# A change to a kernel

A Trainium2 kernel in raw Bass. Each change is traced through the code before it is run; then its result is given, and at the end why.

## The inputs

From the reference program:

~~~python
D_MODEL = 1024
BATCH = 1
SEQ = 1024
DEPTH = 1
DEC_BATCH = 1
DEC_SEQ = 32
PAST_LEN = 1024
CHUNK = 64
Q_BLOCK = 128
HEAD_DIM = 64
FOX_HEADS = 8
DSA_HEADS = 8
DSA_KV_HEADS = 2
IDX_HEADS = 4
IDX_DIM = 64
IDX_TOPK_MAX = 256
ROPE_THETA = 500000.0
ROT_DIM = HEAD_DIM // 4
FOX_WIDTH = FOX_HEADS * HEAD_DIM
DSA_WIDTH = DSA_HEADS * HEAD_DIM
DSA_KV_WIDTH = DSA_KV_HEADS * HEAD_DIM
MIX_WIDTH = FOX_WIDTH + DSA_WIDTH
D_FF = -(-8 * D_MODEL // (3 * 256)) * 256
ALPHA = (2 * DEPTH) ** 0.25
BETA = (8 * DEPTH) ** -0.25
LN_EPS = 1e-5
FORGET_BIAS_INIT = 3.0
IN_SIZES = (FOX_WIDTH, FOX_WIDTH, FOX_WIDTH, FOX_HEADS,
            DSA_WIDTH, DSA_KV_WIDTH, DSA_KV_WIDTH, IDX_HEADS * IDX_DIM, IDX_DIM, IDX_HEADS)
IN_WIDTH = sum(IN_SIZES)
IN_VALUE_PARTS = (2, 6)
kernel_name = "fox_dsa_hybrid_stream_step"
_drawn_inputs = setup_inputs
def setup_inputs(seed: int = 0) -> dict:
    key = jax.random.key(seed)
    ks = jax.random.split(key, 20)
    f32 = jnp.float32
    n = lambda k, s: jax.random.normal(k, s, f32)
    x_prompt = n(ks[0], (BATCH, SEQ, D_MODEL))
    x_sample = n(ks[1], (DEC_BATCH, DEC_SEQ, D_MODEL))
    cache_fox_k = n(ks[2], (DEPTH, DEC_BATCH, PAST_LEN, FOX_HEADS, HEAD_DIM))
    cache_fox_v = n(ks[3], (DEPTH, DEC_BATCH, PAST_LEN, FOX_HEADS, HEAD_DIM)) * BETA
    cache_fox_logf = jax.nn.log_sigmoid(FORGET_BIAS_INIT + n(ks[4], (DEPTH, DEC_BATCH, PAST_LEN, FOX_HEADS)))
    cache_dsa_k = n(ks[5], (DEPTH, DEC_BATCH, PAST_LEN, DSA_KV_HEADS, HEAD_DIM))
    cache_dsa_v = n(ks[6], (DEPTH, DEC_BATCH, PAST_LEN, DSA_KV_HEADS, HEAD_DIM)) * BETA
    cache_idx_k = n(ks[7], (DEPTH, DEC_BATCH, PAST_LEN, IDX_DIM))
    col_scale = jnp.concatenate([jnp.full((sz,), BETA if i in IN_VALUE_PARTS else 1.0, f32)
                                 for i, sz in enumerate(IN_SIZES)])
    w_in = n(ks[8], (DEPTH, D_MODEL, IN_WIDTH)) * D_MODEL ** -0.5 * col_scale
    b_forget = FORGET_BIAS_INIT + 0.5 * n(ks[9], (DEPTH, FOX_HEADS))
    w_out = n(ks[10], (DEPTH, MIX_WIDTH, D_MODEL)) * MIX_WIDTH ** -0.5 * BETA
    ln1_g = 1.0 + 0.05 * n(ks[11], (DEPTH, D_MODEL))
    ln1_b = 0.02 * n(ks[12], (DEPTH, D_MODEL))
    w_gate = n(ks[13], (DEPTH, D_MODEL, D_FF)) * D_MODEL ** -0.5
    w_up = n(ks[14], (DEPTH, D_MODEL, D_FF)) * D_MODEL ** -0.5 * BETA
    w_down = n(ks[15], (DEPTH, D_FF, D_MODEL)) * D_FF ** -0.5 * BETA
    ln2_g = 1.0 + 0.05 * n(ks[16], (DEPTH, D_MODEL))
    ln2_b = 0.02 * n(ks[17], (DEPTH, D_MODEL))
    return {"x_prompt": x_prompt, "x_sample": x_sample,
            "cache_fox_k": cache_fox_k, "cache_fox_v": cache_fox_v, "cache_fox_logf": cache_fox_logf,
            "cache_dsa_k": cache_dsa_k, "cache_dsa_v": cache_dsa_v, "cache_idx_k": cache_idx_k,
            "w_in": w_in, "b_forget": b_forget, "w_out": w_out, "ln1_g": ln1_g, "ln1_b": ln1_b,
            "w_gate": w_gate, "w_up": w_up, "w_down": w_down, "ln2_g": ln2_g, "ln2_b": ln2_b}
def setup_inputs(seed=0):
    import zlib
    import numpy as np
    out = dict(_drawn_inputs(seed))
    spreads = {}
    factors = {'cache_fox_k': 2.694,
     'cache_fox_logf': 8.0,
     'cache_dsa_k': 3.407,
     'cache_idx_k': 3.069,
     'ln1_b': 2.841,
     'ln2_b': 2.88}
    for name, (base, spread) in spreads.items():
        noise = np.random.default_rng([zlib.crc32(name.encode()), seed]).standard_normal(out[name].shape)
        drawn = base * np.exp(spread * noise) if base else spread * noise
        out[name] = __import__('jax').numpy.asarray(drawn.astype(out[name].dtype))
    for name, factor in factors.items():
        out[name] = (out[name] * factor).astype(out[name].dtype)
    return out
~~~

## The kernel

This version passes the check below. Parts that the changes do not touch are left out, as marked.

~~~python
import concourse.bass as bass
from concourse import mybir
F32 = mybir.dt.float32
F32R = mybir.dt.float32r
BF16 = mybir.dt.bfloat16
FP16 = mybir.dt.float16
I32 = mybir.dt.int32
I8 = mybir.dt.int8
I16 = mybir.dt.int16
U16 = mybir.dt.uint16
ALU = mybir.AluOpType
ACT = mybir.ActivationFunctionType
P = 128
D = 1024
KD = D // P
SEQ, NEW, PAST = 1024, 32, 1024
ROWS = SEQ + NEW
# ... lines 18 to 26 left out
D_FF = -(-8 * D // (3 * 256)) * 256
# ... lines 28 to 50 left out
NSEG = len(SEG)
# ... lines 52 to 58 left out
def f32(ap):
    return ap.bitcast(F32)
class Places:
    def __init__(self, nc, start, end):
        self.nc, self.at, self.end = nc, start, end
# ... lines 64 to 71 left out
def build(nc, d):
# ... lines 73 to 101 left out
    c["loaded"] = [nc.alloc_semaphore(f"loaded{i}") for i in range(NT + 1)]
    c["loaded_at"] = [0] * (NT + 1)
    d["down_a"] = nc.dram_tensor("down_a", (7, NB, P, 4 * P), F32, kind="Internal").ap()
    d["down_w"] = nc.dram_tensor("down_w", (4, NB, P, 4 * P), F32, kind="Internal").ap()
    d["kept"] = nc.dram_tensor("kept_rows", (4, P, D), F32, kind="Internal").ap()
# ... lines 107 to 113 stand in the diff
    dsa(nc, d, c)
    c["loaded_at"] = [x + (48, 48, 48, 32, 32, 16, 16, 16, 16)[i] for i, x in enumerate(c["loaded_at"])]
    mix_and_ffn(nc, d, c)
IX = (IDX_H + 1) * HD
# ... lines 118 to 121 left out
          ("fk", [(C_FK, 256)], True), ("fk", [(C_FK + 256, 256)], True),
          ("fq", [(C_FQ, 256)], True), ("fq", [(C_FQ + 256, 256)], True)]
NG = len(GROUPS)
FK = [g[0] for g in GROUPS].index("fk")
# ... lines 126 to 131 stand in the diff
for _g, (_name, _, _tr) in enumerate(GROUPS):
    if _tr:
        UNITS += [(_g, _m, _c) for _m in range(2) for _c in range(NCH)]
    else:
# ... lines 136 to 141 left out
def stack_even(sp, c, c_, to):
    lower, upper, cols = slice(0, HD), slice(HD, P), slice(0, SEQ)
# ... lines 144 to 146 left out
    for part in (lower, upper):
        sp.dma_start(f32(k_hi[part, cols]), f32(c["kT_hi"][lower, c_, cols])).then_inc(c["stacked_even"], 16)
        sp.dma_start(f32(k_lo[part, cols]), f32(c["kT_lo"][lower, c_, cols])).then_inc(c["stacked_even"], 16)
def stack_odd(sp, c, c_):
    lower, upper, cols = slice(0, HD), slice(HD, P), slice(0, SEQ)
    for to, of in (("qT_hi", "qT_lo"), ("kT_hi", "kT_hi"), ("kT_lo", "kT_lo")):
        sp.dma_start(f32(c[to][lower, c_, cols]), f32(c[of][upper, c_, cols])).then_inc(c["stacked_odd"], 16)
def project(nc, d, c):
    from contextlib import ExitStack
    with ExitStack() as ctx:
        def sem(name):
            return ctx.enter_context(nc.semaphore(name))
        tr, rest, end = c["t_region"], c["rest"], c["end"]
        pl = Places(nc, rest, end)
        x_hi = pl("x_hi", [P, KD, ROWS], F32R)
        x_lo = pl("x_lo", [P, KD, ROWS], F32R)
        first = Places(nc, pl.at, pl.at + 4 * KD * 256)
# ... lines 164 to 176 left out
        x_raw = a("x_raw", [P, KD, ROWS], F32)
# ... lines 178 to 187 left out
        w0_raw = b("w0_raw", [P, KD, width(0)], F32)
        w0_hi = b("w0_hi", [P, KD, width(0)], F32R)
        w0_lo = b("w0_lo", [P, KD, width(0)], F32R)
# ... lines 191 to 204 left out
        want = pl("want", [P, NSEG], F32)
# ... lines 206 to 209 left out
        most = pl("most", [P, NSEG], F32)
# ... lines 211 to 215 left out
        pj = ctx.enter_context(nc.psum_tensor("pj", [P, 2, 512], F32))
        pi = ctx.enter_context(nc.psum_tensor("pi", [P, 6 * 512], F32))
        allowed, lowered, offset = (pi[:, c0:c0 + NSEG] for c0 in (1024, 1032, 1040))
        x_loaded, loaded_at = c["loaded"], c["loaded_at"]
        x_hi_done, x_lo_done = sem("x_hi_done"), sem("x_lo_done")
        w0_loaded, w_loaded, w_hi_done, w_lo_done = sem("w0_loaded"), sem("w_loaded"), sem("w_hi_done"), sem("w_lo_done")
# ... lines 222 to 230 left out
        step = sem("step")
# ... lines 232 to 239 left out
        x_rows = d["xT"].rearrange("(k p) n -> k p n", p=P)
# ... lines 241 to 261 left out
        def ranks(j):
# ... lines 263 to 265 left out
            return pi[0:SEG[j][2], at:at + SEG[j][3]]
        def junk(j):
            rows, L = SEG[j][2:]
            if j == NSEG - 1:
                return key_buf[0:rows, :].bitcast(I8)[:, 3072:3072 + L]
            return pi[0:rows, 0:L]
        def marks(i, j):
            at = i * 896
# ... lines 274 to 284 stand in the diff
            return 16 * sum(len(GROUPS[i][1]) for i in range(1, g + 1))
        def stage_value(i):
            return sum({"dkv": 32, "fq": 0}.get(GROUPS[UNITS[STAGED[j]][0]][0], 16)
                       for j in range(i % NSTAGE, i + 1, NSTAGE))
# ... lines 289 to 293 left out
        def ready_in_slot(u):
            k = u - AFTER[0]
            rows = sum(not GROUPS[UNITS[v][0]][2] for v in AFTER)
            return (4 * min(k, rows) + 5 * max(0, k - rows) + 4) // 3
        IDX = [(j, h) for j in range(NSEG) for h in range(IDX_H)]
        last = OF_GROUP[1][IX_GAP]
        BEFORE, BETWEEN = range(last), last
# ... lines 301 to 304 left out
        def _(sp):
            def load_w(g):
                if g >= 2:
                    sp.wait_ge(w_hi_done, g)
                    sp.wait_ge(w_lo_done, g)
                at = 0
                for c0, n in GROUPS[g][1]:
                    sp.dma_start(weights(g)[0][:, :, at:at + n], w_cols[:, :, c0:c0 + n])\
                        .then_inc(w_loaded, 16)
                    at += n
            (c0, n0), (c1, n1) = GROUPS[0][1]
# ... lines 316 to 327 stand in the diff
            for g in range(NG):
                name = GROUPS[g][0]
                if g + 2 < NG:
                    load_w(g + 2)
# ... lines 332 to 384 left out
        def _(act):
            def split_w(g):
# ... lines 387 to 391 left out
                nc.scalar.copy(hi[:, :, 0:n], raw[:, :, 0:n]).then_inc(w_hi_done, 1)
            def copy_out(u):
# ... lines 394 to 420 left out
                nc.scalar.copy(dst, bank(u, rows, n)).then_inc(unit_out, 1)
            def index_hi():
                for t, r0, rows in TILES:
                    act.wait_ge(i_tr, t + 1)
                    src = pi[:, (t % 6) * 512:(t % 6) * 512 + 3 * P].rearrange("p (a r) -> p a r", a=3)
                    nc.scalar.copy(iT_hi[:, :, r0:r0 + rows], src[:, :, 0:rows]).then_inc(i_hi, 1)
            def planes(j):
# ... lines 428 to 430 left out
                nc.scalar.copy(hi_plane(j), halves.bitcast(I16)[:, 1:2 * L:2])
                nc.scalar.copy(lo_plane(j), halves.bitcast(U16)[:, 0:2 * L:2]).then_inc(planes_done, 1)
            def index_relu():
# ... lines 434 to 437 left out
                for n, (j, h) in enumerate(IDX):
# ... lines 439 to 443 left out
                    nc.scalar.activation(relu[n % 2][0:rows, 0:L], pi[0:rows, o:o + L], ACT.Relu)\
                        .then_inc(i_relu, 1)
                    if n in PIECES[PARTS - 1::PARTS]:
                        take(FILLERS[n // PARTS])
# ... lines 448 to 462 stand in the diff
                    split_w(g + 1)
                copy_out(u)
            for u in BEFORE:
# ... lines 466 to 473 left out
            def count(plane, j, bias, into):
# ... lines 475 to 477 left out
                rows, col = SEG[j][2], slice(COL[j], COL[j] + 1)
# ... lines 479 to 511 left out
        def _(pool):
# ... lines 513 to 527 left out
            def split_w(g):
# ... lines 529 to 531 left out
                nc.gpsimd.tensor_tensor(lo[:, :, 0:n], raw[:, :, 0:n], f32(hi[:, :, 0:n]), ALU.subtract)\
                    .then_inc(w_lo_done, 1)
# ... lines 534 to 585 left out
        def _(pe):
            def unit(u, ks=range(KD)):
                g, t, ch = UNITS[u]
                n = width(g)
                _, hi, lo = weights(g)
                if ks[0] == 0:
                    if u and u == OF_GROUP[g][0]:
                        pe.wait_ge(w_lo_done, g + 1)
                    if before_in_bank(u) is not None:
                        pe.wait_ge(unit_out, before_in_bank(u) + 1)
# ... lines 596 to 603 stand in the diff
                        pairs = [(hi[:, k, cols], x_hi[:, k, rows]), (hi[:, k, cols], x_lo[:, k, rows]),
                                 (lo[:, k, cols], x_hi[:, k, rows])]
                    else:
                        _, r0, nr = TILES[t]
                        out = bank(u, nr, n)
                        xh, xl = x_hi[:, k, r0:r0 + nr], x_lo[:, k, r0:r0 + nr]
                        pairs = [(xh, hi[:, k, 0:n]), (xh, lo[:, k, 0:n]), (xl, hi[:, k, 0:n])]
                    for i, (l, r) in enumerate(pairs):
                        mm = nc.tensor.matmul(out, l, r, start=(k == 0 and i == 0), stop=(k == KD - 1 and i == 2))
                if ks[-1] == KD - 1:
                    mm.then_inc(unit_done, 1)
            def index_transposes():
                pe.wait_ge(consts, 5)
                for t, r0, rows in TILES:
# ... lines 618 to 621 left out
                    for a_ in range(3):
                        mm = nc.tensor.transpose(pi[:, o + a_ * P:o + a_ * P + rows],
                                                 ix_row[0:rows, t, a_ * P:(a_ + 1) * P], ident[0:rows, 0:rows])
                    mm.then_inc(i_tr, 1)
            def index_scores():
# ... lines 627 to 629 left out
                for n, (j, h) in enumerate(IDX):
# ... lines 631 to 634 left out
                    part, q = slice(HD * (h % 2), HD * (h % 2) + HD), h // 2
                    if t < NT:
                        qs = slice(t * P, t * P + P)
                        for k0 in range(0, L, 512):
                            ks = slice(k0, min(L, k0 + 512))
                            out = pi[:, o + ks.start:o + ks.stop]
# ... lines 641 to 643 left out
                    else:
                        for k0 in range(0, PAST, 512):
                            nc.tensor.matmul(pi[0:NEW, o + k0:o + k0 + 512], iT_new[part, q, :],
                                             past_ik[part, k0:k0 + 512], start=True, stop=True)
                        mm = nc.tensor.matmul(pi[0:NEW, o + PAST:o + KEYS_S], iT_new[part, q, :],
                                              iT_new[part, 2, :], start=True, stop=True)
# ... lines 650 to 659 stand in the diff
            index_scores()
            for u in AFTER[:-1]:
                unit(u)
            pe.wait_ge(ranked, 1)
            pe.wait_ge(logf_done, 1)
            for t, r0, rows in TILES:
                mm = nc.tensor.transpose(pi[0:FOX_H, r0:r0 + rows], c["logf"][0:rows, t, :], ident[0:rows, 0:rows])
            mm.then_inc(lfT_done, 1)
            unit(AFTER[-1])
            pe.wait_ge(unit_out, AFTER[-2] + 1)
            idle_products(nc, 16, bank(AFTER[-2], P, TC), x_hi[:, 0, 0:P], x_hi[:, 0, 0:TC])
        @block.vector
        def _(dve):
            def key_of(j):
# ... lines 674 to 677 left out
                did(nc.vector.tensor_scalar(k, bits, 31, 2 ** 31 - 1, ALU.arith_shift_right, ALU.bitwise_and))
                settled()
                nc.vector.tensor_tensor(k, k, bits, ALU.bitwise_xor).then_inc(key_done, 1)
            n = [0]
            def did(ins):
                n[0] += 1
# ... lines 684 to 696 stand in the diff
            dve.wait_ge(small_loaded, 48)
            dve.wait_ge(unit_out, OF_GROUP[0][-1] + 1)
            did(nc.vector.tensor_tensor(zf[:, :, :], iwff[:, :, IDX_H:IDX_H + FOX_H],
# ... lines 700 to 703 left out
            for t, r0, rows in TILES:
                dve.wait_ge(i_hi, t + 1)
                src = pi[:, (t % 6) * 512:(t % 6) * 512 + 3 * P].rearrange("p (a r) -> p a r", a=3)
                nc.vector.tensor_tensor(iT_lo[:, :, r0:r0 + rows], src[:, :, 0:rows],
                                        f32(iT_hi[:, :, r0:r0 + rows]), ALU.subtract).then_inc(i_lo, 1)
# ... lines 709 to 712 left out
            nc.vector.scalar_tensor_tensor(c["logf"][:, :, :], zf[:, :, :], 0.0, lz[:, :, :], ALU.min,
                                           ALU.subtract).then_inc(logf_done, 1)
# ... lines 715 to 733 left out
            def count(op, plane, j, against, into=cnt):
                if len(counted) >= 2:
                    dve.wait_ge(step, counted[-2])
                nc.vector.tensor_scalar(marks(len(counted) % 2, j), plane(j), one(j, against), 0.0, op, ALU.add,
                                        accum_out=one(j, into)).then_inc(step, 1)
                n[0] += 1
                counted.append(n[0])
            def reach(p, r, part, last):
                cols = SETS[part]
                dve.wait_ge(act_counted, counts_by(p, r, part))
                dve.wait_ge(step, last)
# ... lines 745 to 750 left out
            def move(p, r, part):
                cols, b = SETS[part], 2.0 ** (BITS - 1 - r)
                dve.wait_ge(step, n[0])
# ... lines 754 to 814 left out
            for j0 in range(0, NSEG, 2):
# ... lines 816 to 820 left out
                for s in range(5):
                    for i, j in enumerate(pair):
                        rows, L = SEG[j][2:]
                        e, r, w = flags(j % 2, j), ranks(j), want[0:rows, j:j + 1]
                        if s == 0:
                            if j >= 2:
                                dve.wait_ge(step, n[0] - 1 - i)
                            did(nc.vector.tensor_scalar(e, side(j), 0.0, None, ALU.is_equal))
                            continue
                        dve.wait_ge(step, n[0] - (len(pair) - 1))
                        if s == 1:
                            if j == 3:
                                dve.wait_ge(w_lo_done, NG)
# ... lines 834 to 849 left out
            nc.vector.tensor_tensor_scan(bias_new[:, :], ones[:, 0:NEW], pi[0:FOX_H, SEQ:ROWS], 0.0, ALU.mult,
                                         ALU.subtract).then_inc(c_done, 1)
# ... lines 852 to 873 left out
        self.batch, self.part, self.at = batch, part, at
        self.items = batch.items[batch.first_item(part):]
        self.cols = slice(at * P, (at + len(self.items)) * P)
# ... lines 877 to 886 left out
        for batch, part in parts:
            self.pieces.append(Piece(batch, part, sum(len(x.items) for x in self.pieces)))
        self.cols = slice(0, sum(len(x.items) for x in self.pieces) * P)
# ... lines 890 to 893 left out
        self.step, self.weighted, self.logits, self.joined = None, [], [], []
def one_by_one(batches):
    return [[(batch, part)] for batch in batches for part in range(len(batch.parts))]
def plan(batches, parts_of_steps, ahead):
# ... lines 898 to 900 left out
        batch.first, batch.last = own[0], own[-1]
# ... lines 902 to 914 left out
    before = list(reversed(batches[0].items))
# ... lines 916 to 920 left out
        it.after = [o for o in items[:n] if o.sample or it.sample or o.small == it.small][-1:]
        if it.sample:
            it.after = items[max(0, n - 2):n]
    did = 0
# ... lines 925 to 952 left out
        after = batches[batch.b + 2]
# ... lines 954 to 970 left out
def attention(nc, ctx, pl, exps, scales, c, tag, batches, parts_of_steps, ahead, source, loads, pe_first, act_first, dve_first, logits, bias,
              sample_values, sample_cols, places, out_sample, sp_beside=None, act_beside=None, pool_beside=None,
              dve_beside=None, pe_between=None, act_between=None, dve_between=None, spread=False, idle=(0, 0, 0)):
    def sem(name):
        return ctx.enter_context(nc.semaphore(f"{tag}_{name}"))
    ident = c["ident"]
    steps, slots, before, items = plan(batches, parts_of_steps, ahead)
# ... lines 978 to 1008 left out
        at = 1024 if it.small else 0
# ... lines 1010 to 1162 left out
    def _(pool):
        scaled = [0]
        def values(g):
            i = groups.index(g)
            if scaled[0]:
                pool.wait_ge(normed, scaled[0])
            if i >= 2:
                pool.wait_ge(pv_done, batches[closes[groups[i - 2]]].last.k + 1)
            v = source(pool, g)
            nc.gpsimd.tensor_copy(v_parts[g % 2][:, :, 0:HD], v).then_inc(v_hi_done, 1)
            pool.wait_ge(v_hi_done, i + 1)
            nc.gpsimd.tensor_tensor(v_parts[g % 2][:, :, HD:2 * HD], v, f32(v_parts[g % 2][:, :, 0:HD]),
                                    ALU.subtract).then_inc(v_lo_done, 1)
# ... lines 1176 to 1195 left out
    def _(dve):
# ... lines 1197 to 1225 left out
        for slot in slots:
            for batch in slot.joined:
                if batch.sample:
                    finish(batch)
                else:
                    dve.wait_ge(tail_done, batch.b + 1)
                    for out, view, _ in places(batch):
                        last = nc.vector.tensor_tensor(out, view(sums(batch)[0:HD, :]), out, ALU.add)
# ... lines 1234 to 1239 left out
            if x and not x.sample:
# ... lines 1241 to 1248 left out
                nc.vector.tensor_tensor(eT_lo[s][:, x.cols], pt[:, x.k % TR_BANKS, x.cols], f32(eT_hi[s][:, x.cols]),
                                        ALU.subtract).then_inc(freed, 1)
            if dve_beside:
                dve_beside(dve, slot, 1)
def fox(nc, d, c):
    from contextlib import ExitStack
    with ExitStack() as ctx:
        def sem(name):
            return ctx.enter_context(nc.semaphore(name))
# ... lines 1258 to 1379 left out
        def dve_first(dve):
# ... lines 1381 to 1385 left out
            for a in range(4):
                for r in range(2):
                    part = slice(r * HD, (r + 1) * HD)
                    col = ((2 * a + r) % 4) * NEW
                    last = nc.vector.tensor_tensor(q_diag[part, a, col:col + NEW], f32(qT_hi[part, a, SEQ:ROWS]),
# ... lines 1391 to 1455 left out
        cols = slice(g * HD, (g + 1) * HD)
# ... lines 1457 to 1461 left out
        _, r0, rows = TILES[t]
        sp.dma_start(c["q_row"][0:rows, t, :], d["dq"][r0:r0 + rows, :]).then_inc(c["loaded"][t], 16)
def dsa(nc, d, c):
    from contextlib import ExitStack
    with ExitStack() as ctx:
        def sem(name):
            return ctx.enter_context(nc.semaphore(name))
# ... lines 1469 to 1494 left out
        q_loaded, loaded_at = c["loaded"], c["loaded_at"]
# ... lines 1496 to 1526 left out
        def transpose_q(pe, n):
            t = Q_ORDER[n]
            rows, q = TILES[t][2], q_bank(n)
            pe.wait_ge(q_loaded[t], loaded_at[t] + 16)
# ... lines 1531 to 1574 left out
        def round_k(act, i):
            x, cols = k_views(i)
            act.wait_ge(k_tr, i + 1)
            nc.scalar.copy(kT_hi[:, 0:2, cols], x).then_inc(k_hi, 1)
# ... lines 1579 to 1599 left out
        def lower_k(dve, i):
            x, cols = k_views(i)
            dve.wait_ge(k_hi, i + 1)
            nc.vector.tensor_tensor(kT_lo[:, 0:2, cols], x, f32(kT_hi[:, 0:2, cols]), ALU.subtract).then_inc(k_lo, 1)
        def lower_q(dve, n):
# ... lines 1605 to 1610 left out
            for r in range(2):
                part, other = slice(r * HD, (r + 1) * HD), slice((1 - r) * HD, (2 - r) * HD)
                if t < NT:
                    last = nc.vector.scalar_tensor_tensor(qT[other, r::2, cols], q[part, :, :], SCALE,
# ... lines 1615 to 1688 left out
        last = batches[2 * NT - 1]
# ... lines 1690 to 1699 left out
        def act_beside(act, slot):
# ... lines 1701 to 1704 left out
            for k in W_ACT.get(n, ()):
                act.wait_ge(w_loaded[k % W_RAW], w_at[k % W_RAW] + 16 * (k // W_RAW + 1))
                nc.scalar.copy(w_hi[:, k, :], w_raw[k % W_RAW][:, :]).then_inc(wo_hi_done, 1)
            if n == M_FIRST:
                act.wait_ge(S["sems"]["pv_done"], batches[NT - 1].last.k + 1)
                act.wait_ge(S["sems"]["normed"], 2 * (both + 1))
                nc.scalar.copy(mT_hi[:, :, :], mT[:, :, first_cols]).then_inc(m_hi, 1)
# ... lines 1712 to 1727 left out
class Norm:
# ... lines 1729 to 1735 left out
        self.step, self.var_done, self.rstd_done = self.signals = signals
# ... lines 1737 to 1740 left out
    def settled(self, dve, ins):
        self.n += 1
        ins.then_inc(self.step, 1)
        dve.wait_ge(self.step, self.step_at())
# ... lines 1745 to 1751 left out
    def half(self, t, h):
        ins = self.nc.vector.bn_stats(self.stats[:, t, 6 * h:6 * h + 6], self.y[:, t, 512 * h:512 * h + 512])
        self.n += 1
        ins.then_inc(self.step, 1)
    def gather(self, dve, t):
        dve.wait_ge(self.step, self.step_at())
# ... lines 1758 to 1783 left out
def mix_out(nc, d, c, sem, pp, t_rows):
# ... lines 1785 to 1805 left out
    py = pp[:, 4:8, :].rearrange("p b n -> p (b n)")
    x_loaded, x_at = c["loaded"][5:7], c["loaded_at"][5:7]
    w_lo_done, m_hi, m_lo = c["wo_lo_done"], c["mT_hi_done"], c["mT_lo_done"]
# ... lines 1809 to 1813 left out
    def sync(sp):
        def load_x(p):
# ... lines 1816 to 1818 left out
            if p == 2:
                sp.wait_ge(x_loaded[0], x_at[0] + 32)
            sp.dma_start(x_row[p % 2][:, :], d["x"][r0:r0 + rows, :]).then_inc(x_loaded[p % 2], 16)
# ... lines 1822 to 1825 left out
        sp.wait_ge(x_loaded[0], x_at[0] + 16)
        sp.dma_start(rows_out[0:NEW, NT, :], d["x"][SEQ:ROWS, :]).then_inc(x_loaded[0], 16)
        for p in range(2, NT):
            load_x(p)
    def tensor(pe, before_last, within_last):
        for p in range(NT):
# ... lines 1832 to 1838 left out
            for half in range(2):
                cols = slice(512 * half, 512 * half + 512)
                out = py[:, 1024 * (p % 2) + 512 * half:1024 * (p % 2) + 512 * half + 512]
                for k in range(KD):
                    if p == 0 and half == 0:
                        pe.wait_ge(w_lo_done, k + 1)
# ... lines 1845 to 1865 left out
    def scalar(act):
        def mix_hi(p):
# ... lines 1868 to 1873 left out
            nc.scalar.copy(high[:, :, 0:rows], mT[:, :, r0:r0 + rows]).then_inc(m_hi, 1)
        mix_hi(1)
        act.wait_ge(tr_done, 1)
        nc.scalar.copy(mT[:, :, SEQ:ROWS], pt).then_inc(s_copied, 1)
        for p in range(2, NT):
# ... lines 1879 to 1881 left out
            if p == SAMPLE_AT + 1:
                act.wait_ge(product, SAMPLE_AT + 1)
                nc.scalar.copy(s_lower[:, :], ys[NEW:2 * NEW, :]).then_inc(s_copied, 1)
# ... lines 1885 to 1905 left out
    def vector(dve, beside):
        for n, p in enumerate(order_of_places):
            rows, t = TILES[MIX_ORDER[p]][2], MIX_ORDER[p]
            if p == NT:
                y = rows_out[0:NEW, NT, :]
                dve.wait_ge(x_loaded[0], x_at[0] + 32)
# ... lines 1912 to 1916 left out
            else:
# ... lines 1918 to 1922 left out
                dve.wait_ge(x_loaded[p % 2], x_at[p % 2] + 16 * (p // 2 + 1 + (p % 2 == 0 and p > 0)))
# ... lines 1924 to 1930 left out
NB = D_FF // (2 * P)
# ... lines 1932 to 1939 left out
S_OUT = 2 * NB + 3
# ... lines 1941 to 1947 left out
A_AT = {"A11": 0, "A12": 1, "A22": 2, "S1": 3, "S2": 4, "S3": 5, "S4": 6}
W_AT = {"T1": 0, "T3": 1, "T4": 2, "T2": 3}
OPENS = [True, False, True, True, False, False, True]
# ... lines 1951 to 1961 stand in the diff
    return s + 1 - sum(1 for p in range(2, 7) if p * NB + NB - 1 < s)
def added_at(p, i, k):
    return sum(4 * len(ADDED[x]) for x in range(p)) + i * len(ADDED[p]) + k + 1
# ... lines 1965 to 1970 left out
S_HIGHS = {"first": ["B12", "B22 kept", "B11", "B21"], "T1": ["T1"], "T2": ["T2"], "rest": ["T3", "T4", "B22"]}
EARLY = [("S", "first"), ("B11", 0), ("B11", 1), ("B11", 2), ("B21", 0)]
# ... lines 1973 to 1986 left out
def copied(name, j, part=None):
# ... lines 1988 to 2000 left out
def mix_and_ffn(nc, d, c):
    from contextlib import ExitStack
    with ExitStack() as ctx:
        def sem(name):
            return ctx.enter_context(nc.semaphore(name))
# ... lines 2006 to 2012 left out
        first = -(-nc.sbuf_base // 64) * 64
# ... lines 2014 to 2037 left out
        for name, at in (("T1", [gated_at + j * 2 * D for j in range(4)]),
                         ("T2", [c["x_row0_at"], c["x_row0_at"] + 2 * D, c["ln1_gain_at"], c["ln1_gain_at"] + 2 * D])):
# ... lines 2040 to 2056 left out
        at = Places(nc, gated_at, spare_at)
# ... lines 2058 to 2068 left out
        w_mixed, w_hi_done, w_lo_done, product_done = sem("w_mixed"), sem("w_hi_done"), sem("w_lo_done"), sem("product_done")
# ... lines 2070 to 2073 left out
        (t_loaded, t_stored, s_stored), (t_loaded_at, t_stored_at, s_stored_at) = c["loaded"][6:9], c["loaded_at"][6:9]
# ... lines 2075 to 2084 left out
        NM = 2 * NB
# ... lines 2086 to 2114 left out
        def _(sp):
            def load(m):
                if m >= 2:
                    sp.wait_ge(w_lo_done, NQ * (m - 1))
# ... lines 2119 to 2131 left out
            def load_t(n):
# ... lines 2133 to 2137 left out
                for f in range(2):
                    rows = d["w_down"][(2 * b + f) * P:(2 * b + f + 1) * P, :].rearrange("p (h n) -> p h n", h=2)
                    sp.dma_start(t_parts[n % 2][:, 2 * f:2 * f + 2, :], rows[:, :, at:at + 2 * P]).then_inc(t_loaded, 16)
# ... lines 2141 to 2147 left out
            def load_step(s):
                p, b = s // NB, s % NB
                left, right, _ = DOWN[p]
                if s >= RAWS:
                    sp.wait_ge(lo_done, s - RAWS + 1)
                else:
                    sp.wait_ge(*[(w_lo_done, NP - NQ), (product_done, NP - NQ + 3), (w_lo_done, NP), (product_done, NP - NQ + 6)][s])
                if left[0] == "S":
                    sp.wait_ge(s_stored, s_stored_at + 16 * (b + 1))
                else:
                    sp.wait_ge(a_stored, 48 * (b + 1))
                raw, loaded = raws[s % RAWS], raw_loaded[s % RAWS]
                sp.dma_start(raw[:, 0:4 * P], d["down_a"][A_AT[left], b]).then_inc(loaded, 16)
                if wide(s):
                    f = 2 * b + p
                    sp.dma_start(raw[:, 4 * P:12 * P], d["w_down"][f * P:(f + 1) * P, :]).then_inc(loaded, 16)
                elif right == "B22":
                    f = 2 * b + 1
                    sp.dma_start(raw[:, 4 * P:8 * P], d["w_down"][f * P:(f + 1) * P, 512:D]).then_inc(loaded, 16)
                else:
                    sp.wait_ge(t_stored, t_stored_at + 32 * (b + 1))
                    sp.dma_start(raw[:, 4 * P:8 * P], d["down_w"][W_AT[right], b]).then_inc(loaded, 16)
# ... lines 2170 to 2175 left out
            sp.wait_ge(h_tr, transposed("T4", 3))
            load(1)
            sp.dma_start(d["kept"].rearrange("t p n -> p t n"), y[:, 4:NT, :]).then_inc(rows_moved, 16)
            for m in range(NM):
                if m % 2 == 0 and m:
                    store_a(m // 2 - 1)
                    store_s(m // 2 - 1)
                for n in T_OF.get(m, ()):
                    store_t(n)
                for n in T_OF.get(m + 1, ()):
                    load_t(n)
                if m + 2 < NM:
# ... lines 2188 to 2195 stand in the diff
            store_a(NB - 1)
            load_step(6)
            store_s(NB - 1)
            load_step(7)
            for s in range(8, STEPS):
                load_step(s)
# ... lines 2202 to 2211 left out
            for i, t in enumerate(LN_ROUND[1][2:]):
                for half in range(2):
                    sp.wait_ge(shifted_done, 2 * i + half + 1)
                    cols = slice(512 * half, 512 * half + 512)
# ... lines 2216 to 2218 left out
        def _(pe):
# ... lines 2220 to 2261 left out
            pe.wait_ge(w_lo_done, 1)
# ... lines 2263 to 2272 left out
            pe.wait_ge(w_lo_done, 2)
# ... lines 2274 to 2280 left out
            pe.wait_ge(w_lo_done, 3)
# ... lines 2282 to 2285 left out
            pe.wait_ge(w_lo_done, 4)
# ... lines 2287 to 2293 left out
            pe.wait_ge(w_lo_done, 5)
# ... lines 2295 to 2302 left out
            pe.wait_ge(w_lo_done, 6)
            pe.wait_ge(h_lo, lowered_at("T4", 3))
            products(5, 5).then_inc(product_done, 1)
            pe.wait_ge(w_lo_done, 7)
            pe.wait_ge(c22_done, 1)
            products(6, 6).then_inc(product_done, 1)
            for m in range(1, NM):
                for q in range(NQ):
                    n = m * NQ + q
                    pe.wait_ge(w_lo_done, n + 1)
# ... lines 2313 to 2333 left out
            def before_tile(p, i):
                if p == 0:
                    pe.wait_ge(*((c11_done, NB) if i < 2 else (u3_done, NM)))
                elif p == 1:
                    pe.wait_ge(added, added_at(0, i, 2))
                elif p == 2:
                    pe.wait_ge(*((c12_done, NM) if i < 2 else (sample_out, 3)))
# ... lines 2341 to 2357 left out
            def sample_product(s):
# ... lines 2359 to 2361 left out
                if s == 0:
                    pe.wait_ge(c21_done, NM)
# ... lines 2364 to 2372 left out
            for p in range(7):
                first, late = p * NB, (p + 1) * NB - TILE_BY_TILE[p]
# ... lines 2375 to 2389 left out
        def _(act):
            def split(n):
# ... lines 2392 to 2403 left out
                nc.scalar.copy(w_hi[n % 2][:, :, :], weight(m, name)).then_inc(w_hi_done, 1)
# ... lines 2405 to 2416 left out
            def highs(name, j):
# ... lines 2418 to 2420 left out
                nc.scalar.copy(cols_of(j)(hi[name]), bank_area(name, j)).then_inc(h_hi, 1)
            def sample_highs(part):
                if part == "first":
                    act.wait_ge(h_tr, transposed("S", "first"))
                    nc.scalar.copy(s_sum("T4"), s_block("B12")).then_inc(h_hi, 1)
                    nc.scalar.copy(s_sum("B22"), s_block("B22")).then_inc(h_hi, 1)
                    for of in ("B11", "B21"):
                        nc.scalar.copy(s_cols(hi[of]), s_block(of)).then_inc(h_hi, 1)
# ... lines 2429 to 2431 left out
                for name in S_HIGHS[part]:
                    nc.scalar.copy(s_cols(hi[name]), s_sum(name)).then_inc(h_hi, 1)
            def keep_p1(m):
# ... lines 2435 to 2437 left out
                nc.scalar.copy(two(p1[:, :]), area("X")).then_inc(p1_copied, 1)
# ... lines 2439 to 2485 left out
            def split_step(s):
# ... lines 2487 to 2492 left out
                elif before % NB == NB - 1 and not wide(before):
                    act.wait_ge(tile_done, 4 * (before // NB + 1))
                else:
                    act.wait_ge(use_done, uses_up_to(before))
                nc.scalar.copy(hs[:, 0:n], raws[s % RAWS][:, 0:n]).then_inc(hi_done, 1)
            for s in range(STEPS):
# ... lines 2499 to 2501 left out
                elif s == 3:
                    act.wait_ge(s_kept, NB)
                    act.wait_ge(c12_done, NM)
                    nc.scalar.copy(a_pair[:, :, 0:NEW], a_s[:, :, :]).then_inc(pair_hi, 1)
                elif s == S_OUT:
                    act.wait_ge(use_done, 2 * NB)
                    act.wait_ge(c12_done, NM)
# ... lines 2509 to 2515 left out
        def _(pool):
            mix_gpsimd(pool)
            def split(n):
# ... lines 2519 to 2522 left out
                nc.gpsimd.tensor_tensor(w_lo[n % 2][:, :, :], weight(m, SCHEME[q][0]), f32(w_hi[n % 2][:, :, :]),
                                        ALU.subtract).then_inc(w_lo_done, 1)
# ... lines 2525 to 2530 left out
            def differences(name, j):
# ... lines 2532 to 2543 left out
                nc.gpsimd.tensor_tensor(t_rows[name][j][:, :], left[:, :], right[:, :], ALU.subtract).then_inc(rows_made, 1)
# ... lines 2545 to 2587 left out
        def _(dve):
            def mix_weights(m, names):
                dve.wait_ge(w_loaded[m % 2], w_at[m % 2] + 16 * (m // 2 + 1))
                for name in names:
                    if m >= 1:
                        dve.wait_ge(w_lo_done, NQ * (m - 1) + at_of(m - 1, Q_OF[name]) + 1)
                    x, z, op = {"S1": ("A21", "A22", ALU.add), "S2": ("S1", "A11", ALU.subtract),
                                "S3": ("A11", "A21", ALU.subtract), "S4": ("A12", "S2", ALU.subtract)}[name]
# ... lines 2596 to 2598 left out
            def lower_step(s):
                n = 12 * P if wide(s) else 8 * P
                _, hs, ls = slots[s % SLOTS]
                dve.wait_ge(hi_done, s + 1)
                nc.vector.tensor_tensor(ls[:, 0:n], raws[s % RAWS][:, 0:n], f32(hs[:, 0:n]), ALU.subtract).then_inc(lo_done, 1)
            def sum_activations(b):
                dve.wait_ge(times_up, 3 * (b + 1))
                dve.wait_ge(c11_done, b + 1)
                if b == NB - 1:
                    dve.wait_ge(w_lo_done, NP)
# ... lines 2609 to 2612 left out
                def part(i):
                    return s_parts[b == NB - 1][:, i - 1, :].rearrange("p (c n) -> p c n", c=2)
                a11, a12, a21, a22 = (prompt(of_gated(x)) for x in ("C11", "C21", "C12", "C22"))
                for i, (out, left, right, op) in enumerate(((part(1), a21, a22, ALU.add), (part(3), a11, a21, ALU.subtract),
                                                            (part(2), part(1), a11, ALU.subtract),
                                                            (part(4), a12, part(2), ALU.subtract))):
                    if i >= 2:
# ... lines 2620 to 2626 stand in the diff
                        dve.wait_ge(t_summed, 4 * n + i)
                    nc.vector.tensor_tensor(out, left, right, ALU.subtract).then_inc(t_summed, 1)
            def lows(name, j):
                if name == "S":
                    return sample_lows(j)
                dve.wait_ge(h_hi, copied(name, j))
                nc.vector.tensor_tensor(cols_of(j)(lo[name]), bank_area(name, j), f32(cols_of(j)(hi[name])), ALU.subtract)\
                    .then_inc(h_lo, 1)
            def sample_lows(part):
                dve.wait_ge(h_hi, copied("S", part))
                if part == "first":
                    for name, left, right in (("T1", s_sum("T4"), s_block("B11")), ("T2", s_sum("B22"), s_sum("T1")),
# ... lines 2639 to 2643 left out
                        nc.vector.tensor_tensor(s_sum(name), left, right, ALU.subtract).then_inc(t_made, 1)
                    for of in ("B11", "B21"):
                        last = nc.vector.tensor_tensor(s_cols(lo[of]), s_block(of), f32(s_cols(hi[of])), ALU.subtract)
                else:
                    for name in S_HIGHS[part]:
                        last = nc.vector.tensor_tensor(s_cols(lo[name]), s_sum(name), f32(s_cols(hi[name])), ALU.subtract)
# ... lines 2650 to 2670 left out
            for m in range(NM):
# ... lines 2672 to 2679 left out
                if m and m + 1 < NM:
# ... lines 2681 to 2692 left out
                for x in T_OF.get(m, ())[:1]:
                    sum_weights(x)
                if m == NM - 1:
                    lower_step(0)
                dve.wait_ge(product_done, n + 6)
                if up:
                    dve.wait_ge(times_up, 3 * b + 1)
                nc.vector.tensor_tensor(two(other[:, :] if up else of_gated("C21")), two(u3[:, :]), area("V"), ALU.subtract)\
                    .then_inc(c21_done, 1)
                if m == NM - 1:
                    lower_step(1)
                if m + 1 < NM:
                    mix_weights(m + 1, ("S4",) if m else ("S1", "S2", "S3", "S4"))
                for x in T_OF.get(m, ())[1:]:
                    sum_weights(x)
                dve.wait_ge(product_done, n + 7)
                if up:
                    dve.wait_ge(times_up, 3 * b + 2)
                nc.vector.tensor_tensor(two(other[:, :] if up else of_gated("C12")), area("Z"), two(u2[:, :]), ALU.add)\
                    .then_inc(c12_done, 1)
            def add(p, i):
                dve.wait_ge(tile_done, 4 * p + i + 1)
                if p == 0:
                    dve.wait_ge(rows_moved, 48)
                for k, (t0, half) in enumerate(ADDED[p]):
                    o, new = y[:, t0 + i, 512 * half:512 * half + 512], pp[:, DOWN[p][2] + i, :]
                    before = added_before(p, (t0, half))
                    if before is None:
                        ins = nc.vector.scalar_tensor_tensor(o, o, ALPHA, new, ALU.mult, ALU.add)
                    else:
                        dve.wait_ge(added, added_at(before, i, ADDED[before].index((t0, half))))
                        ins = nc.vector.tensor_tensor(o, o, new, ALU.subtract if p == 6 else ALU.add)
# ... lines 2725 to 2728 left out
            def add_samples():
                o = y[0:NEW, NT, :].rearrange("p (h n) -> p h n", h=2)
                dve.wait_ge(use_done, 2 * NB)
# ... lines 2732 to 2830 left out
~~~

## The check

Each version is built for the chip and then run in the instruction-level simulator with its race detector on. The run must end, and the outputs must be finite and agree with the reference within bounds. A version can fail by a data race, a semaphore race, a deadlock, NaN or inf, wrong values, a read of memory that it has not written, or a refusal by the build. The simulator fills memory that was never written with NaN and refuses most reads of bytes that still belong to an earlier tile. The race detector takes semaphore waits and drains, with what follows from them, as order. Queue order serves between TensorE's matmuls and transposes, except in the row-tile case below; on another engine it does not order a compute instruction's write after an earlier compute instruction's read, whatever the distance. It also counts as data races, when nothing orders them, two engines on one PSUM bank and 32-partition quadrant, reads included; two matmuls from different row tiles of one tiling mode into one bank and quadrant; and two Pool instructions in which different Q7 cores both read or both write the same 16 partitions, the cores being counted from each operand's start partition. A wait on an engine's compute instruction covers its earlier compute instructions. Most reads of SBUF or PSUM bytes last written under another tensor's name are refused, padding included.

## Change 1, to the kernel above

~~~diff
--- before.py
+++ after.py
@@ -107,7 +107,7 @@
     for name in ("stacked_even", "stacked_odd", "kb_loaded0", "c_done", "bias_stored", "lf_loaded"):
         c[name] = nc.alloc_semaphore("fox_" + name)
     project(nc, d, c)
-    c["loaded_at"] = [x + 32 * (k < KD) for k, x in enumerate(c["loaded_at"])]
+    c["loaded_at"] = [x + 48 * (k < KD) for k, x in enumerate(c["loaded_at"])]
     for name in ("dsa_k_loaded", "wo_hi_done", "wo_lo_done", "mT_hi_done", "mT_lo_done"):
         c[name] = nc.alloc_semaphore(name)
     fox(nc, d, c)
@@ -126,6 +126,7 @@
 PARTS = 8
 IX_GAP = 3
 TOGETHER = 4
+X_PARTS = [slice(0, TOGETHER * P), slice(TOGETHER * P, ROWS)]
 def width(g):
     return sum(n for _, n in GROUPS[g][1])
 UNITS = []
@@ -274,11 +275,12 @@
             return key_buf[0:SEG[j][2], :].bitcast(BF16)[:, at:at + SEG[j][3]]
         def bank_number(u):
             if u < AFTER[0]:
-                return u if u < TOGETHER else u % 2
+                return u if u < 2 * TOGETHER else u % 2
             return (0, 2, 3, 4, 1)[(u - AFTER[0]) % 5]
         def bank(u, rows, n):
             b = bank_number(u)
-            return pj[0:rows, b, 0:n] if b < 2 else pi[0:rows, 512 * (b + 1):512 * (b + 1) + n]
+            at = 512 * ((b + 1) % 6)
+            return pj[0:rows, b, 0:n] if b < 2 else pi[0:rows, at:at + n]
         def before_in_bank(u):
             return max((v for v in range(u) if bank_number(v) == bank_number(u)), default=None)
         def loads_of(g):
@@ -316,12 +318,15 @@
             sp.dma_start(w0_raw[:, :, n0:n0 + n1], w_cols[:, :, c1:c1 + n1]).then_inc(w0_loaded, 16)
             for k in range(KD):
                 sp.dma_start(w0_raw[:, k, 0:n0], w_cols[:, k, c0:c0 + n0]).then_inc(x_loaded[k], 16)
-                sp.dma_start(x_raw[:, k, :], x_rows[k]).then_inc(x_loaded[k], 16)
+                sp.dma_start(x_raw[:, k, X_PARTS[0]], x_rows[k][:, X_PARTS[0]]).then_inc(x_loaded[k], 16)
+            for k in range(KD):
+                sp.wait_ge(x_hi_done, k + 1)
+                sp.dma_start(x_raw[:, k, X_PARTS[1]], x_rows[k][:, X_PARTS[1]]).then_inc(x_loaded[k], 16)
             sp.dma_start(cos[:, :, :], d["cos"]).then_inc(small_loaded, 16)
             sp.dma_start(sin[:, :, :], d["sin"]).then_inc(small_loaded, 16)
             sp.dma_start(bf[:, :], d["b_forget"].partition_broadcast(P)).then_inc(small_loaded, 16)
             load_w(1)
-            sp.wait_ge(x_lo_done, KD)
+            sp.wait_ge(x_lo_done, 2 * KD)
             for r in range(2):
                 sp.dma_start(past_ik[r * HD:(r + 1) * HD, :], d["past_ikT"]).then_inc(past_loaded, 16)
             n_out = 0
@@ -448,15 +453,20 @@
                     if h == 1 and j >= 1:
                         planes(j - 1)
                 planes(NSEG - 1)
+            act.wait_ge(step, 1)
+            nc.scalar.copy(most[:, 0:1], want[:, 0:1])
             act.wait_ge(w0_loaded, 16)
             for k in range(KD):
                 act.wait_ge(x_loaded[k], loaded_at[k] + 32)
                 last = nc.scalar.copy(w0_hi[:, k, :], w0_raw[:, k, :])
                 if k == KD - 1:
                     last.then_inc(w_hi_done, 1)
-                nc.scalar.copy(x_hi[:, k, :], x_raw[:, k, :]).then_inc(x_hi_done, 1)
+                nc.scalar.copy(x_hi[:, k, X_PARTS[0]], x_raw[:, k, X_PARTS[0]]).then_inc(x_hi_done, 1)
+            for k in range(KD):
+                act.wait_ge(x_loaded[k], loaded_at[k] + 48)
+                nc.scalar.copy(x_hi[:, k, X_PARTS[1]], x_raw[:, k, X_PARTS[1]]).then_inc(x_hi_done, 1)
             split_w(1)
-            act.wait_ge(x_lo_done, KD)
+            act.wait_ge(x_lo_done, 2 * KD)
             def take(u):
                 g = UNITS[u][0]
                 if u == OF_GROUP[g][0] and 1 <= g < NG - 1:
@@ -596,8 +606,8 @@
                     if bank_number(u) >= 2 and u >= AFTER[0]:
                         pe.wait_ge(i_relu, len(IDX))
                 for k in ks:
-                    if u == 0:
-                        pe.wait_ge(x_lo_done, k + 1)
+                    if u in (0, TOGETHER):
+                        pe.wait_ge(x_lo_done, u // TOGETHER * KD + k + 1)
                     if GROUPS[g][2]:
                         out = bank(u, P, TC)
                         cols, rows = slice(t * P, (t + 1) * P), slice(ch * TC, (ch + 1) * TC)
@@ -650,10 +660,11 @@
                     mm.then_inc(i_qk, 1)
                     if n in PIECES:
                         unit(FILLERS[n // PARTS], range(KD)[n % PARTS * KD // PARTS:(n % PARTS + 1) * KD // PARTS])
-            for k in range(KD):
-                for u in range(TOGETHER):
-                    unit(u, (k,))
-            for u in BEFORE[TOGETHER:]:
+            for first in (0, TOGETHER):
+                for k in range(KD):
+                    for u in range(first, first + TOGETHER):
+                        unit(u, (k,))
+            for u in BEFORE[2 * TOGETHER:]:
                 unit(u)
             index_transposes()
             unit(BETWEEN)
@@ -684,13 +695,17 @@
                 ins.then_inc(step, 1)
             def settled():
                 dve.wait_ge(step, n[0])
-            for k in range(KD):
-                dve.wait_ge(x_hi_done, k + 1)
-                last = nc.vector.tensor_tensor(w0_lo[:, k, :], w0_raw[:, k, :], f32(w0_hi[:, k, :]), ALU.subtract)
-                if k == KD - 1:
-                    last.then_inc(w_lo_done, 1)
-                nc.vector.tensor_tensor(x_lo[:, k, :], x_raw[:, k, :], f32(x_hi[:, k, :]), ALU.subtract)\
-                    .then_inc(x_lo_done, 1)
+            did(nc.vector.memset(want[:, 0:1], 0.0))
+            for part in range(2):
+                for k in range(KD):
+                    dve.wait_ge(x_hi_done, part * KD + k + 1)
+                    if part == 0:
+                        last = nc.vector.tensor_tensor(w0_lo[:, k, :], w0_raw[:, k, :], f32(w0_hi[:, k, :]), ALU.subtract)
+                        if k == KD - 1:
+                            last.then_inc(w_lo_done, 1)
+                    cols = X_PARTS[part]
+                    nc.vector.tensor_tensor(x_lo[:, k, cols], x_raw[:, k, cols], f32(x_hi[:, k, cols]), ALU.subtract)\
+                        .then_inc(x_lo_done, 1)
             dve.wait_ge(consts, 2)
             for j in range(4):
                 did(nc.vector.tensor_copy(c["causal_s16"][j * NEW:(j + 1) * NEW, :], c["causal16"][0:NEW, 0:NEW]))
@@ -1951,11 +1966,8 @@
 TILE_BY_TILE = [4, 0, 0, 3, 0, 0, LATE]
 ADDED = [[(0, 1), (4, 0), (4, 1)], [(0, 0)], [(0, 1)], [(4, 1)], [(0, 1)], [(4, 0), (4, 1)], [(4, 0)]]
 STEPS = 7 * NB
-T_TWICE = (5, 9, 13, 17)
-T_OF = {}
-for _m in range(3, 2 * NB - 1):
-    _n = sum(len(x) for x in T_OF.values())
-    T_OF[_m] = range(_n, _n + 1 + (_m in T_TWICE))
+T_OF = {m: (m - 2,) for m in range(2, 2 * NB - 2)}
+T_OF[2 * NB - 2], T_OF[2 * NB - 1] = (2 * NB - 4, 2 * NB - 3), (2 * NB - 2, 2 * NB - 1)
 def wide(s):
     return s < 2 * NB
 def uses_up_to(s):
@@ -2188,8 +2200,8 @@
                     load(m + 2)
             sp.wait_ge(s_stored, s_stored_at + 16 * (NB - 1))
             sp.dma_start(y[:, 6:NT, :], d["kept"][2:4].rearrange("t p n -> p t n")).then_inc(rows_moved, 16)
+            load_step(0)
             sp.wait_ge(t_stored, t_stored_at + 16 * NM)
-            load_step(0)
             sp.dma_start(y[:, 4:6, :], d["kept"][0:2].rearrange("t p n -> p t n")).then_inc(rows_moved, 16)
             for s in range(1, 6):
                 load_step(s)
@@ -2620,7 +2632,7 @@
                         dve.wait_ge(s_summed, 4 * b + 2 * i - 3)
                     nc.vector.tensor_tensor(out, left, right, op).then_inc(s_summed, 1)
             def sum_weights(n):
-                dve.wait_ge(t_loaded, t_loaded_at + 32 * (n + 1))
+                dve.wait_ge(t_loaded, t_loaded_at + 32 * (next(x[-1] for x in T_OF.values() if n in x) + 1))
                 b11, b12, b21, b22 = (t_parts[n % 2][:, i, :] for i in range(4))
                 for i, (out, left, right) in enumerate(((b11, b12, b11), (b12, b22, b12), (b22, b22, b11), (b21, b22, b21))):
                     if i >= 2:
~~~

### Trace

1. Hunks, in order.
 - `loaded_at` grows by 48 instead of 32 for the first KD = 8 semaphores.
 - `X_PARTS` = columns 0:512 and 512:1056.
 - `bank_number` and `bank` give units 0 to 7 a bank each, with a new `at = 512 * ((b + 1) % 6)` in `pi`.
 - SP loads `x_raw` in two parts; the second waits on `x_hi_done`.
 - ACT: a copy of `want[:, 0:1]` into `most[:, 0:1]`, then `x_hi` in two parts.
 - PE: `x_lo_done` waits for u in (0, 4); two rounds of four units.
 - DVE: a memset of `want[:, 0:1]` on `step`, then two parts of `x_lo`.
 - `T_OF` is rebuilt, `load_step(0)` goes above the `t_stored` wait, and `sum_weights` waits for the whole pair's loads.

2. Semaphore counts for x. Per k, `x_loaded[k]` gets 16 (weights), 16 (part 0) and 16 (part 1): 48, matching `48 * (k < KD)`. Could the part 1 DMA help meet ACT's wait for `loaded_at[k] + 32`? SP issues it only after `sp.wait_ge(x_hi_done, k + 1)`, and that increment comes from an ACT copy behind the wait for 32. The Trainium skill's DMA page warns about two DMAs in flight sharing one semaphore; here the first two are both needed for 32, and the third starts after the wait has passed.

3. Progress there. ACT needs `step` 1 (DVE's first instruction) and `w0_loaded` 16 (SP's earlier DMA); neither depends on part 1. `x_hi_done` and `x_lo_done` reach 16, and the printed waits for `2 * KD` agree. Waiters in omitted lines cannot be checked.

4. PE reads. Units 0 to 3 are row tiles 0 to 3, rows 0:512, so part 0. Units 4 to 7 are rows 512:1024 of part 1. At k = 0, u = 0 waits for 1 and u = 4 for 9; at k = 7 they wait for 8 and 16. Unit 8 (rows 1024:1056) follows the wait for 16. `w0_lo[:, k]` is written on DVE before the signalling `x_lo` instruction, so the same wait covers it.

5. Banks. b = 0, 1 are in `pj`; b = 2..7 give `pi` banks 3, 4, 5, 0, 1, 2, all distinct. The later units use b up to 4, whose places stay 3, 4, 5. Can `index_transposes` overwrite units 4 to 7 in `pi` before they are copied out? Unit 10 uses bank 0, whose previous user is unit 8, so PE waits for `unit_out` 9 before the transposes. ACT's `copy_out` increments in unit order, so units 0 to 7 are out by then.

6. `want` and `most`. DVE's memset raises `step` to 1, ACT waits for it before the copy, and DVE's `x_hi_done` wait then covers ACT's read and write. `n[0]` counts the memset through `did`, so the relative DVE waits shift along. Other writers of `want` lie in omitted lines.

7. `T_OF`. D_FF = 11 * 256 = 2816, so NB = 11 and NM = 22. New entries: m = 2 → (0), m = 3 → (1), ..., m = 19 → (17), m = 20 → (18, 19), m = 21 → (20, 21). All 22 items are there once. The old table ended at m = 20; the new one puts two items in the last trip.

8. First and middle trips. At m = 1 SP does `load_t(0)`, at m = 2 `store_t(0)` then `load_t(1)`. The load now comes one trip earlier, before `store_s(0)`; whether `load_t` itself waits for the `kept` store lies in omitted lines. At m = 19: `store_t(17)`, then `load_t(18)` and `load_t(19)`. DVE at m = 20 waits for 32 * 20 before item 18; both loads were issued by then, and load 20 is issued only after `store_t(19)`. The counts hold.

9. Last trip on SP, m = 21: `for n in T_OF.get(m, ()): store_t(n)` runs items 20 and 21. `store_t(21)` is a DMA out of bytes that DVE writes in `sum_weights(21)`; its body is not printed, but a store of those sums likely waits on `t_summed`, the only signal `sum_weights` gives. `load_step(0)` is printed after this loop, so it is behind `store_t(21)` on SP.

10. Last trip on DVE, m = 21. `for x in T_OF.get(m, ())[:1]` runs `sum_weights(20)` only. Then `if m == NM - 1: lower_step(0)` executes `dve.wait_ge(hi_done, 1)`. Further on comes `lower_step(1)` with `hi_done` 2, and only afterwards `for x in T_OF.get(m, ())[1:]` runs `sum_weights(21)`.

11. Can `hi_done` reach 1? It comes from ACT's `nc.scalar.copy(hs[:, 0:n], raws[s % RAWS][:, 0:n])`, whose data is loaded by `load_step(0)`. That gives a cycle: DVE at `lower_step(0)` needs ACT, ACT needs `load_step(0)`, SP is at `store_t(21)`, and that needs `sum_weights(21)`, which DVE has queued behind `lower_step(0)`.

12. Does moving `load_step(0)` above `sp.wait_ge(t_stored, t_stored_at + 16 * NM)` break the cycle? It would clear that one wait, but the store in the m loop is earlier still. A second cycle also stands: `load_step(1)` is behind the `t_stored` wait for all 22 stores, while DVE's `lower_step(1)` precedes `sum_weights(21)`. With the old table, m = 21 had no items, so both sums and stores were over by then.

13. `load_step(0)` itself: it waits for `w_lo_done` NP - NQ and `a_stored` 48, both earlier events; nothing wrong with its placement by itself.

14. Weighing. The projection half closes on printed lines. The early `load_t(0)` is only an open question. The cycle in the last feed-forward trip does not depend on timing: DVE, ACT and SP would wait on each other on every schedule, so the run is expected to stop there with no end.

Verdict before the run: it deadlocks (chance of passing: 4 in 100).

### Result

The version deadlocked.

~~~text
DeadlockException: Deadlock detected!
simulate(): machine quiescent with 6 timeline(s) still parked — deadlock:
  Core 0: ACT waits for SP, SP waits for DVE, DVE waits for ACT.
  Core 0: ACT is stuck at I-16440 (EventSemaphore, just before kernel.py:2509): loaded2 (Sem102) is 96 and must be >= 128. SP I-9505 (DMACopy, kernel.py:2172) would add 16, but comes 3 instructions after I-9500, where SP is stuck; 39 more instructions would add to it.
  Core 0: SP is stuck at I-9500 (DMACopy, kernel.py:2158): t_summed (Sem240) is 84 and must be >= 88. DVE I-18271 (TensorTensor, kernel.py:2640) would add 1, but comes 4 instructions after I-18264, where DVE is stuck; 3 more instructions would add to it.
  Core 0: DVE is stuck at I-18264 (TensorTensor, kernel.py:2615): down_hi_done (Sem241) is 0 and must be >= 1. ACT I-16441 (TensorCopy, kernel.py:2509) would add 1, but comes 1 instruction after I-16440, where ACT is stuck; 76 more instructions would add to it.
  Core 0: PL is stuck at I-17179 (EventSemaphore, just before kernel.py:2542): c21_done (Sem232) is 21 and must be >= 22. DVE I-18267 (TensorTensor, kernel.py:2712) would add 1, but comes 2 instructions after I-18264, where DVE is stuck.
  Core 0: PE is stuck at I-14563 (EventSemaphore, just before kernel.py:2363): down_lo_done (Sem242) is 0 and must be >= 1. DVE I-18264 (TensorTensor, kernel.py:2615) would add 1, but DVE is stuck at it; 76 more instructions would add to it.
~~~

## Trying a fix

Steps 10 to 12 found it. SP at I-9500 wants t_summed 88 = 4 * 22 and has 84; ACT's loaded2 lacks 128 - 96 = 32 from load_step(0); DVE's hi_done is 0. In trip 21, sum_weights(21) must precede lower_step(0), which also frees lower_step(1).

~~~diff
--- before.py
+++ after.py
@@ -2703,5 +2703,5 @@
                 nc.vector.tensor_tensor(two(other[:, :] if up else of_gated("C22")), area("Z"), two(u3[:, :]), ALU.add)\
                     .then_inc(c22_done, 1)
-                for x in T_OF.get(m, ())[:1]:
+                for x in T_OF.get(m, ())[:1 + (m == NM - 1)]:
                     sum_weights(x)
                 if m == NM - 1:
@@ -2716,5 +2716,5 @@
                 if m + 1 < NM:
                     mix_weights(m + 1, ("S4",) if m else ("S1", "S2", "S3", "S4"))
-                for x in T_OF.get(m, ())[1:]:
+                for x in T_OF.get(m, ())[1 + (m == NM - 1):]:
                     sum_weights(x)
                 dve.wait_ge(product_done, n + 7)
~~~

Both last sums now need only loads that SP issued in trip 20, so store_t(21) can start, load_step(0) and load_step(1) follow, and every item is still summed once. The counts do not change. Risks are a race: the early load_t(0), the consecutive pairs in left-out load_t, or load_step(0) running beside the last stores. The printed waits favour a pass. Chance of passing: 70 in 100.

The patched version passed the check.

The run confirms that the cycle is gone, in the simulator only, since the patched version was not run on a chip. The patch cures it; both edits are needed, or item 21 would be summed twice or not at all. It gives up `lower_step(0)` ahead of item 21's sum. The cause's "must precede `lower_step(0)`" is too strong: `load_step(0)` issued before `store_t(21)`, with `lower_step(1)` after the sum, would also break both waits. The forecast's doubt about left-out `load_t` was a guess; the check found no race.

## Why change 1 failed

The deciding rule, from the code and the message, is that each queue stops at its unmet wait, so work queued behind that wait cannot supply it. Before the change the table ended at m = 20, and all sums preceded `lower_step(0)`; that kept this order. A chip would hang too: the Trainium skill's page on debugging hangs lists unsatisfiable semaphore waits as a cause.

The trace in hindsight. The forecast was right. Steps 9 to 11 decided it, and they hold.

Step 9 inferred the unprinted wait in `store_t`; the result settles it. Step 13 takes `a_stored` 48 for step 0, which rests on the left-out `DOWN` table. Step 8's doubt about the early `load_t(0)`, and the omitted writers of `want` in step 6, are closed by the patched version, which keeps those edits. Step 12's second cycle, through `load_step(1)`, was not run by itself. The patched version does not have it: `lower_step(1)` now follows `sum_weights(21)`.

To carry over. When a work table is shifted so that items land in a later trip, list per engine what that trip already queues before and between the items, and check that no wait there needs work that another queue reaches only after a step that needs a later item.
